# A change to a kernel

A Trainium2 kernel in raw Bass. Each change is traced through the code before it is run; then its result is given, and at the end why.

## The inputs

From the reference program:

~~~python
D_MODEL = 1024
BATCH = 1
SEQ = 256
DEPTH = 1
GRID_W = 64
CTX_LEN = 256
EPS = 1e-6
RET_HEADS = 4
RET_QK_DIM = 128
RET_V_DIM = 256
RET_QK_WIDTH = RET_HEADS * RET_QK_DIM
RET_V_WIDTH = RET_HEADS * RET_V_DIM
RET_CHUNK = 128
ROPE_BASE = 10000.0
HY_WIDTH = 512
HY_SHORT = 3
HY_POS_DIM = 33
HY_BANDS = (HY_POS_DIM - 1) // 2
HY_FFN = 64
HY_DECAY_TARGET = 1e-2
HY_FAST_PCT = 0.3
HY_SLOW_PCT = 1.5
N_GROUPS = 4
EXPERTS_PER_GROUP = 8
N_EXPERTS = N_GROUPS * EXPERTS_PER_GROUP
TOP_K = 2
EXPERT_HIDDEN = 512
MOE_BLOCK = 128
IN_WIDTH = 2 * RET_QK_WIDTH + 2 * RET_V_WIDTH + 3 * HY_WIDTH + 2 * D_MODEL
IN_SPLITS = (RET_QK_WIDTH, 2 * RET_QK_WIDTH, 2 * RET_QK_WIDTH + RET_V_WIDTH, 2 * RET_QK_WIDTH + 2 * RET_V_WIDTH, 2 * RET_QK_WIDTH + 2 * RET_V_WIDTH + 3 * HY_WIDTH, 2 * RET_QK_WIDTH + 2 * RET_V_WIDTH + 3 * HY_WIDTH + D_MODEL)
DEPTH_2 = 2
GROUP_W = D_MODEL // N_GROUPS
HEAD_DIM = 64
N_HEADS = GROUP_W // HEAD_DIM
NA_WIN_ROWS = 8
NA_WIN_COLS = 16
def setup_inputs(seed=0):
    out = dict(first_inputs(seed))
    for name, value in second_inputs(seed + 1).items():
        if name != "x":
            out[name + "_2"] = value
    return out
def setup_inputs(seed=0):
    import zlib
    import numpy as np
    out = dict(_drawn_inputs(seed))
    spreads = {}
    factors = {'norm1_g': 3.118,
     'norm2_g': 2.702,
     'b_in': 4.908,
     'hy_conv_b': 6.227,
     'hy_ffn_b1': 8.0,
     'hy_ffn_freq': 7.681,
     'hy_ffn_b2': 8.0,
     'router_group_b': 8.0,
     'router_expert_b': 7.102,
     'norm1_g_2': 8.0,
     'norm2_g_2': 4.669,
     'na_rpb_2': 59.807,
     'sgu_ln_g_2': 8.0,
     'sgu_ln_b_2': 8.0,
     'sgu_b_2': 8.0,
     'diff_lq1_2': 8.0,
     'diff_lk1_2': 8.0,
     'diff_lq2_2': 8.0,
     'diff_lk2_2': 8.0,
     'diff_subln_g_2': 64.0,
     'final_g_2': 9.064}
    for name, (base, spread) in spreads.items():
        noise = np.random.default_rng([zlib.crc32(name.encode()), seed]).standard_normal(out[name].shape)
        drawn = base * np.exp(spread * noise) if base else spread * noise
        out[name] = jnp.asarray(drawn.astype(out[name].dtype))
    for name, factor in factors.items():
        out[name] = (out[name] * factor).astype(out[name].dtype)
    return out
~~~

## The kernel

This version passes the check below. Parts that the changes do not touch are left out, as marked.

~~~python
from contextlib import ExitStack, contextmanager
import math
import numpy as np
import concourse.bass as bass
from concourse import mybir
F32 = mybir.dt.float32
ALU = mybir.AluOpType
ACT = mybir.ActivationFunctionType
AX_X = mybir.AxisListType.X
P = 128
D = 1024
DT = D // P
T = 256
TT = T // P
# ... lines 15 to 25 left out
GROUPS = 4
PER_GROUP = 8
EXPERTS = GROUPS * PER_GROUP
HIDDEN = 512
HT = HIDDEN // P
CAP = 32
QUAD = 4
QUADS = EXPERTS // QUAD
IN_W = 2 * QK_W + 2 * V_W + 3 * HY + 2 * D
LAYERS = 2
GW = 256
HD = 64
# ... lines 38 to 56 left out
    out, at = {}, 0
# ... lines 58 to 61 left out
def build(nc, a, out):
    ctx = ExitStack()
    with ctx:
        def sem(name):
            return ctx.enter_context(nc.semaphore(name))
        def sb(name, shape, scope=ctx):
            return scope.enter_context(nc.sbuf_tensor(name, shape, F32))
        bank = [ctx.enter_context(nc.psum_tensor(f"bank{i}", [P, 512], F32)) for i in range(8)]
# ... lines 70 to 79 left out
        at = {}
# ... lines 81 to 171 left out
        def load_ahead(sp, last, upto=None):
# ... lines 173 to 182 left out
        sems = {"act_order": sem("act_order"), "dve_order": sem("dve_order")}
# ... lines 184 to 186 left out
        def S(name):
            if name not in sems:
                if spare:
                    sems[name] = spare.pop()
                else:
                    sems[name] = sem(f"signal{made[0]}")
                    made[0] += 1
                counts[name] = 0
            return sems[name]
        @contextmanager
        def stage():
            with nc.Block() as block:
                if retired:
                    @block.gpsimd
                    def _(pool):
                        for s in retired:
                            pool.sem_clear(s)
                yield block
            settled.update(freed)
            spare.extend(retired)
            retired.clear()
            for name in [n for n in sems if not n.endswith("_order")]:
                retired.append(sems.pop(name))
        def in_turn(eng, order):
            def step(ins, name=order):
                s = S(name)
                ins.then_inc(s, 1)
                counts[name] += 1
                eng.wait_ge(s, counts[name])
            return step
        def all_of(eng, *instructions, order="dve_order"):
            for ins in instructions:
                ins.then_inc(sems[order], 1)
                counts[order] += 1
            eng.wait_ge(sems[order], counts[order])
        col_at, n_cols = offsets(COLS)
        row_at, n_rows = offsets(ROWS)
        row2_at, n_rows2 = offsets(ROWS2)
# ... lines 225 to 229 left out
        xT = sb("xT", [P, DT, T])
        cT = sb("cT", [P, DT, T])
        hT = sb("hT", [P, DT, 2 * T])
        tmp = sb("tmp", [P, DT, 2 * T])
        conds = sb("conds", [P, DT, 4])
        cond_pair = sb("cond_pair", [P, 2, DT, 32])
        ones = sb("ones", [P, P])
        eps = sb("eps", [P, 1])
        rstd = sb("rstd", [P, 2 * T])
        mods = [sb(f"mod{i}", [P, 48, 2]) for i in range(1 + LAYERS)]
        mod = mods[0]
        gain = sb("gain", [P, DT, 2])
        base = sb("base", [P, n_base])
        router_b = sb("router_b", [P, GROUPS + EXPERTS])
        ident = base[:, 0:P]
        def C0(name, n=None):
            o, w = base_at[name]
            return base[:, o:o + (w if n is None else n)]
        def col(name, i=0, n=1):
            return cols[:, col_at[name][0] + i:col_at[name][0] + i + n]
# ... lines 250 to 278 left out
            def act(self, act, c):
                act.wait_ge(S(self.chunk), c + 1)
                if c >= self.depth:
                    act.wait_ge(S(self.turns), c - self.depth + 1)
                nc.scalar.copy(self.part[c % self.depth], self.sums[c % self.depth][:, :]).then_inc(S(self.parted), 1)
            def dve(self, dve, c):
                for n in ([c - 1] if c >= 1 else []) + ([c] if c == len(self.jobs) - 1 else []):
                    dve.wait_ge(S(self.turns), n + 1)
                    sums = self.turned[n % self.depth][:, :].rearrange("p (j g c) -> p j c g", j=4, g=4)[:, :, 0:2, :]
                    nc.vector.tensor_reduce(self.jobs[n][1], sums, AX_X, ALU.add).then_inc(S(self.added), 1)
            def load(self, sp):
                load_ahead(sp, self.jobs[-1][0])
        def four_of(name, mod, first, pair):
            first_chunk = at[name][0]
            where = at[name] if isinstance(at[name], list) else [first_chunk + n for n in range(4)]
            return [(where[n], mod[:, 4 * (first + n):4 * (first + n) + 4, :], pair) for n in range(4)]
        def add_ada_bias(mod, lo, hi, bias):
            return nc.vector.tensor_tensor(mod[:, lo:hi, :], mod[:, lo:hi, :],
                                           bias.rearrange("p (i a) -> p i a", a=1).to_broadcast([P, hi - lo, 2]), ALU.add)
# ... lines 298 to 305 left out
        def biased(dst, b, func=ACT.Identity):
            return ("s", lambda e, p: e.activation(dst, p, func, bias=b))
        x_tokens = lambda k: hT[:, k, 0:T]
        xs, cs = slice(0, T), slice(T, 2 * T)
        with ExitStack() as b1:
# ... lines 311 to 333 left out
            with ExitStack() as br:
# ... lines 335 to 338 left out
                with ExitStack() as qkv:
# ... lines 340 to 497 left out
                        def _(sp):
                            sp.dma_start(hy_w1, a["hy_w1"]).then_inc(S("mlp_loaded"), 16)
                            sp.dma_start(feats, a["feats"]).then_inc(S("mlp_loaded"), 16)
                            sp.dma_start(hy_w2, a["hy_w2"]).then_inc(S("mlp_loaded"), 16)
                            sp.dma_start(hy_vec, a["hy_vec"]).then_inc(S("mlp_loaded"), 16)
                            load_ahead(sp, -1, 1)
                            sp.dma_start(xT[:, :, :], a["xT"]).then_inc(S("x_loaded"), 16)
                            load_ahead(sp, -1, ADA0)
                            load_ahead(sp, at["ada"][0], in0[0] + 1)
                            sp.dma_start(cT[:, :, :], a["ctxT"]).then_inc(S("ctx_loaded"), 16)
                            sp.dma_start(c1[:, :], a["const1"]).then_inc(S("const_loaded"), 16)
                            sp.dma_start(rows[:, 0:QK_W + V_W], a["rows"][:, 0:QK_W + V_W].to_broadcast([P, QK_W + V_W]))\
                                .then_inc(S("rows_loaded"), 16)
                            sp.dma_start(early[:, 0:2 * 512], a["early"][:, 0:2 * 512]).then_inc(S("early_loaded"), 16)
                            load_ahead(sp, max(t[0] for t in tiles))
# ... lines 513 to 555 left out
                                all_of(dve, *[nc.vector.tensor_scalar(D_of(h), two_tiles(E1("after")), log_g[:, h:h + 1], None,
                                                                      ALU.mult) for h in range(HEADS)])
# ... lines 558 to 711 left out
                    with stage() as block:
# ... lines 713 to 839 left out
                        def _(sp):
                            load_ahead(sp, at["ret_o"][0] + 1)
                            sp.wait_ge(S("mix_tile"), MIX)
                            sp.dma_start(cT[:, :, :], a["ctx2T"]).then_inc(S("ctx_loaded"), 16)
                            load_ahead(sp, at["out"][0] + 1)
                        @block.vector
                        def _(dve):
# ... lines 847 to 950 left out
                        def _(act):
# ... lines 952 to 956 left out
                            for t in range(TT):
                                act.wait_ge(S("z_turned"), t + 1)
                                nc.scalar.copy(zt[:, t, :], bank[4 + t][:, :]).then_inc(S("zt_ready"), 1)
                            ada.act(act, 0)
                            for n in range(2 * HEADS):
# ... lines 962 to 964 left out
                                nc.scalar.copy(ST[:, n, :], bank[4 + n % 2][:, 0:VD]).then_inc(S("state_out"), 1)
                            ada.act(act, 1)
                            for n in range(4):
                                act.wait_ge(S("z_spec"), n + 1)
                                nc.scalar.copy((ZR, ZR, ZS, ZS)[n][:, n % 2, :], bank[n][:, :]).then_inc(S("z_spec_out"), 1)
# ... lines 970 to 977 left out
                            for h in range(HEADS):
# ... lines 979 to 982 left out
                                nc.scalar.copy(src, bank[h][:, :].rearrange("p (a t) -> p a t", a=2)).then_inc(S("ret_out"), 1)
# ... lines 984 to 996 left out
                            for i in range(4):
                                act.wait_ge(S("out_added"), i + 1)
                                nc.scalar.activation(tmp[:, i, cs], xT[:, i, :], ACT.Square).then_inc(S("x_sq"), 1)
# ... lines 1000 to 1002 left out
                            for k in range(DT):
                                act.wait_ge(S("ctx_unit"), k + 1)
                                nc.scalar.activation(hT[:, k, cs], hT[:, k, cs], ACT.Identity, bias=mods[1][:, k, 1:2])
                                if k % 2 == 1:
                                    i = 4 + k // 2
                                    act.wait_ge(S("out_added"), i + 1)
                                    nc.scalar.activation(tmp[:, i, cs], xT[:, i, :], ACT.Square).then_inc(S("x_sq"), 1)
# ... lines 1010 to 1012 left out
        with ExitStack() as b2:
            c2 = sb("c2", [P, n_c2], b2)
            sgu_b = sb("sgu_b", [P, LAYERS, 2, P], b2)
            sgu_w = sb("sgu_w", [P, LAYERS, 4, P], b2)
# ... lines 1017 to 1019 left out
            rows2 = sb("rows2", [P, n_rows2], b2)
            weight = sb("weight", [P, TT, EXPERTS], b2)
            chosen = sb("chosen", [P, TT, EXPERTS], b2)
            over = sb("over", [P, TT, EXPERTS], b2)
            flag = sb("flag", [P, 1], b2)
            flag_i = b2.enter_context(nc.sbuf_tensor("flag_i", [P, 1], mybir.dt.int32))
# ... lines 1026 to 1029 left out
            def row2(name, i=0, n=None):
                o, w = row2_at[name]
                return rows2[:, o + i:o + i + (w if n is None else n)]
            def C2(name, i=0, n=None):
                o, w = c2_at[name]
                return c2[:, o + i:o + i + (w if n is None else n)]
            lam_init = [0.8 - 0.6 * math.exp(-0.3 * l) for l in range(LAYERS)]
            beside_experts = b2.enter_context(ExitStack())
            work = sb("ctx_work", [P, 16, T], beside_experts)
# ... lines 1039 to 1073 stand in the diff
            prob = [work[:, 10:12, :], work[:, 0:2, :]]
            probT = work[:, 12:16, :].rearrange("p (m j) t -> p m j t", m=2)
            sq_c = work[:, 0:8, :]
            yT_c = tmp[:, 0:4, :].rearrange("p a (b t) -> p (a b) t", t=T)
            spec_c = tmp[:, 4:6, :]
            lnsq_c = tmp[:, 6, :].rearrange("p (n c) -> p n c", n=TT)
# ... lines 1080 to 1109 left out
            def ctx_pe(pe, g, i):
# ... lines 1111 to 1182 left out
            def ctx_act(act, g, i):
# ... lines 1184 to 1227 left out
            def ctx_dve(dve, g, i):
                tt, ts = nc.vector.tensor_tensor, nc.vector.tensor_scalar
# ... lines 1230 to 1326 left out
            def attend_dve(dve, s):
                if s < UNITS:
                    for m in range(2):
                        dve.wait_ge(K("score"), 2 * s + m + 1)
                        nc.vector.tensor_reduce(stat[:, s % 2, 0, m:m + 1], score_bank(s, m),
                                                AX_X, ALU.min).then_inc(K("max"), 1)
# ... lines 1333 to 1381 left out
            def ctx_act_beside(act, g, n):
# ... lines 1383 to 1389 left out
                if g == 5 and n == 3:
                    act.wait_ge(K("dsum"), 1)
                    nc.scalar.activation(dsq_c, bank[4][:, :], ACT.Sqrt, bias=eps[:, 0:1]).then_inc(K("droot"), 1)
# ... lines 1393 to 1396 left out
                if g == CTX_FF1 - 1 and n == 2:
                    for k in range(DT):
                        act.wait_ge(K("n2_unit"), k + 1)
                        nc.scalar.activation(hT[:, k, cs], hT[:, k, cs], ACT.Identity, bias=mods[1][:, 24 + k, 1:2])\
                            .then_inc(K("h2"), 1)
            def ctx_dve_beside(dve, g, n):
# ... lines 1403 to 1413 left out
                if g == CTX_FF1 - 1 and n == 1:
                    all_of(dve, nc.vector.scalar_tensor_tensor(
                        out=gain[:, :, 1:2], in0=mods[1][:, 32:40, 1:2], scalar=1.0,
                        in1=col("norm2_g_2", 0, 8).rearrange("p (k a) -> p k a", a=1), op0=ALU.add, op1=ALU.mult))
                    dve.wait_ge(K("n2_root"), 1)
                    all_of(dve, nc.vector.reciprocal(rstd[:, cs], rstd[:, cs]))
                    for k in range(DT):
# ... lines 1421 to 1584 stand in the diff
                    return {1: (0, 1), 3: (2, 3)}.get(i, ())
                with stage() as block:
                    @block.tensor
                    def _(pe):
# ... lines 1589 to 1626 left out
                        def scatter(q, half_d):
                            if half_d == 0:
                                pe.wait_ge(S("moe_y"), 2 * q + 2)
                                pe.wait_ge(S("moe_rows"), 2 * min(q + 1, QUADS - 1) + 2)
                            for k in range(4 * half_d, 4 * half_d + 4):
                                if k >= 4 and k % 2 == 0:
                                    pe.wait_ge(S("moe_added"), DT * q + k - 2)
                                mm = pe.matmul(side[(k // 2) % 2][:, (k % 2) * T:(k % 2 + 1) * T], yb[:, k * P:(k + 1) * P],
# ... lines 1635 to 1640 stand in the diff
                                ctx_pe(pe, 3 * q, i)
                                if q >= 1 and i < 2:
                                    scatter(q - 1, i)
                                if q < QUADS:
# ... lines 1645 to 1658 left out
                            for i in range(4):
# ... lines 1660 to 1662 left out
                                if i == 1 and q + 1 < QUADS:
# ... lines 1664 to 1666 left out
                                for n in pieces_after(i):
                                    down_piece(q, n)
# ... lines 1669 to 1680 stand in the diff
                                ctx_act(act, 3 * q, i)
                                if q < QUADS:
                                    for n in pieces_after(i):
                                        ctx_act_beside(act, 3 * q, n)
                            if q == QUADS:
# ... lines 1686 to 1692 left out
                            for i in range(4):
                                ctx_act(act, 3 * q + 2, i)
                                if i == 0:
                                    act.wait_ge(S("moe_turn"), q + 1)
                                    nc.scalar.copy(hidT, four(up[0])).then_inc(S("moe_hidT"), 1)
# ... lines 1698 to 1702 left out
                            nc.scalar.copy(yb[:, 0:512], up[1][:, :]).then_inc(S("moe_y"), 1)
                    @block.vector
                    def _(dve):
                        def rows(q):
                            dve.wait_ge(S("moe_gather"), 2 * q + 2)
                            nc.vector.tensor_copy(rowsT[:, 4:8, :], four(side[1])).then_inc(S("moe_rows"), 1)
                        def add(q, half_d):
                            for k in range(4 * half_d, 4 * half_d + 4):
                                dve.wait_ge(S("moe_scatter"), DT // 2 * q + k // 2 + 1)
                                nc.vector.scalar_tensor_tensor(out=xT[:, k, :],
# ... lines 1713 to 1718 stand in the diff
                                ctx_dve(dve, 3 * q, i)
                                if q >= 1 and i < 2:
                                    add(q - 1, i)
                                if q < QUADS:
# ... lines 1723 to 1740 left out
                            nc.vector.tensor_copy(yb[:, 512:1024], up[0][:, :]).then_inc(S("moe_y"), 1)
            beside_experts.close()
            with ExitStack() as s:
# ... lines 1744 to 1753 left out
                with stage() as block:
                    ov_pe, ov_load = S("over_pe"), S("over_loaded")
                    @block.sync
                    def _(sp):
                        with if_over(sp):
                            with sp.Fori(0, QUADS) as q:
                                for x in range(QUAD):
                                    sp.wait_ge(ov_pe, (q * QUAD + x) * STEPS + 1)
                                    for m in range(3):
                                        dst = w2_all if m == 2 else w13[:, m, :]
                                        v = a[EXPERT_W[m]][bass.ds(q, 1), :, :, x * HIDDEN:(x + 1) * HIDDEN]
                                        sp.dma_start(dst.rearrange("p (n c) -> p n c", n=8),
                                                     v.rearrange("a n p c -> p (a n) c")).then_inc(ov_load, 16)
                    @block.tensor
                    def _(pe):
# ... lines 1769 to 1800 left out
                    def _(act):
                        with if_over(act):
                            with act.Fori(0, QUADS) as q:
                                for x in range(QUAD):
                                    e = q * QUAD + x
                                    act.wait_ge(ov_pe, e * STEPS + 2)
                                    nc.scalar.copy(wrow[:, :], bank[4][:, 0:T]).then_inc(S("over_row"), 1)
                                    for h in range(HT):
                                        act.wait_ge(ov_pe, e * STEPS + (3 + h))
                                        act.wait_ge(S("over_hid"), e * HT + (h + 1))
                                        nc.scalar.activation(silu[:, h % 2, :], bank[6 + h % 2][:, 0:T], ACT.Silu)\
                                            .then_inc(S("over_act"), 1)
                    @block.vector
                    def _(dve):
# ... lines 1815 to 1837 left out
            W = sb("second_work", [P, FT, T], second)
# ... lines 1839 to 1849 left out
            ada_part = [W[:, i:i + 2, :].rearrange("p a t -> p (a t)") for i in (28, 30)]
# ... lines 1851 to 1882 left out
            with stage() as block:
                @block.tensor
                def _(pe):
                    def in_tile(l, n):
# ... lines 1887 to 1900 left out
                        dst = in_bank(l, n)[:, 0:T]
# ... lines 1902 to 2100 left out
                def _(sp):
                    def load_biases(l):
                        for h in range(HEADS):
                            for r in range(4):
                                sp.dma_start(biases[(r % 2) * GRID_W:(r % 2 + 1) * GRID_W, 2 * h + r // 2, :],
                                             a["rpb"][l, h, :, 7 - r:11 - r, :].rearrange("q i c -> q (i c)"))\
                                    .then_inc(S("biases_loaded"), 16)
                    load_biases(0)
                    load_ahead(sp, at["ff1_0"][0] - 1)
                    sp.wait_ge(S("exp"), 2 * UNITS)
                    load_biases(1)
                    load_ahead(sp, at["ff2_1"][0] + 15)
                    store(sp)
# ... lines 2114 to 2415 left out
    ident = np.eye(P, dtype=f32)
# ... lines 2417 to 2420 left out
        part = u // (2 * n_freq)
        v = u % (2 * n_freq)
        first = v < n_freq
# ... lines 2424 to 2461 left out
    c2 = {
        "swap": swap2, "cos": cos2, "sin": sin2,
        "token_dft": tile(np.concatenate([np.cos(a1), np.sin(a1)], 1)),
        "channel_dft": np.concatenate([blk(np.cos(a2)), -blk(np.sin(a2))], 1),
        "window": np.where(inside, 0.0, -1e30), "head_mean": np.kron(np.eye(2), np.ones((HD, HD))) / HD,
    }
# ... lines 2468 to 2483 left out
    base, const1, early, const2, feats = constants()
# ... lines 2485 to 2500 left out
    sgu_b = x["sgu_b_2"].reshape(LAYERS, 2, 2, P).transpose(2, 0, 1, 3)
# ... lines 2502 to 2529 left out
~~~

## The check

Each version is built for the chip and then run in the instruction-level simulator with its race detector on. The run must end, and the outputs must be finite and agree with the reference within bounds. A version can fail by a data race, a semaphore race, a deadlock, NaN or inf, wrong values, a read of memory that it has not written, or a refusal by the build. The simulator fills memory that was never written with NaN and refuses most reads of bytes that still belong to an earlier tile. The race detector takes semaphore waits and drains, with what follows from them, as order. Queue order serves between TensorE's matmuls and transposes, except in the row-tile case below; on another engine it does not order a compute instruction's write after an earlier compute instruction's read, whatever the distance. It also counts as data races, when nothing orders them, two engines on one PSUM bank and 32-partition quadrant, reads included; two matmuls from different row tiles of one tiling mode into one bank and quadrant; and two Pool instructions in which different Q7 cores both read or both write the same 16 partitions, the cores being counted from each operand's start partition. A wait on an engine's compute instruction covers its earlier compute instructions. Most reads of SBUF or PSUM bytes last written under another tensor's name are refused, padding included.

## Change 1, to the kernel above

~~~diff
--- before.py
+++ after.py
@@ -1039,35 +1039,11 @@
             stat = sb("ctx_stat", [P, 2, 3, 2], beside_experts)
             lnst_c = sb("ctx_lnst", [P, TT, 2], beside_experts)
             gl_c = sb("ctx_gl", [P, 1], beside_experts)
-            routing = beside_experts.enter_context(ExitStack())
-            router = sb("router", [P, DT, GROUPS + EXPERTS], routing)
             kept = {}
             def K(name):
                 if name not in kept:
                     kept[name] = sem("ctx_" + name)
                 return kept[name]
-            with stage() as block:
-                @block.vector
-                def _(dve):
-                    all_of(dve, nc.vector.reciprocal(rstd[:, xs], rstd[:, xs]))
-                    for k in range(DT):
-                        nc.vector.scalar_tensor_tensor(out=hT[:, k, xs], in0=xT[:, k, :], scalar=gain[:, k, 0:1],
-                                                       in1=rstd[:, xs], op0=ALU.mult, op1=ALU.mult)\
-                            .then_inc(S("n2_unit"), 1)
-                @block.scalar
-                def _(act):
-                    for k in range(DT):
-                        act.wait_ge(S("n2_unit"), k + 1)
-                        nc.scalar.activation(hT[:, k, xs], hT[:, k, xs], ACT.Identity, bias=mods[0][:, 24 + k, 0:1])
-                @block.sync
-                def _(sp):
-                    sp.dma_start(router[:, :, :], a["router_w"]).then_inc(K("router"), 16)
-                    sp.dma_start(rows2[:, :], a["rows2"].to_broadcast([P, n_rows2])).then_inc(K("tables"), 16)
-                    sp.dma_start(c2[:, :], a["const2"]).then_inc(K("tables"), 16)
-                    for h in range(2):
-                        sp.dma_start(sgu_b[h * HD:(h + 1) * HD, :, :, :], a["sgu_b"][h:h + 1].to_broadcast([HD, LAYERS, 2, P]))\
-                            .then_inc(K("tables"), 16)
-                    sp.dma_start(sgu_w[:, :, :, :], a["sgu_wT"]).then_inc(K("tables"), 16)
             IN_TILE, OUT_TILE, FF1_TILE, FF2_TILE = 0, 18, 26, 58
             aT_c, naq_c, dfq_c = work[:, 0:2, :], work[:, 2:4, :], work[:, 4:6, :]
             su_c, sv_c = work[:, 6:8, :], work[:, 8:10, :]
@@ -1421,164 +1397,31 @@
                         nc.vector.scalar_tensor_tensor(out=hT[:, k, cs], in0=cT[:, k, :], scalar=gain[:, k, 1:2],
                                                        in1=rstd[:, cs], op0=ALU.mult, op1=ALU.mult)\
                             .then_inc(K("n2_unit"), 1)
-            with ExitStack() as s:
-                L = sb("L", [P, TT, GROUPS + EXPERTS], s)
-                small = sb("small", [P, TT, 16], s)
-                wide4 = [sb(f"wide4_{i}", [P, TT, GROUPS], s) for i in range(3)]
-                wide32 = [sb(f"wide32_{i}", [P, TT, EXPERTS], s) for i in range(4)]
-                ada = Modulations(four_of("ada2_router", mods[1], 8, 1), bank[2:4], bank[4:6], [tmp[:, 0, :], tmp[:, 1, :]],
-                                  ident)
-                with stage() as block:
-                    @block.tensor
-                    def _(pe):
-                        pe.wait_ge(K("router"), 16)
-                        for t in range(TT):
-                            for k in range(DT):
-                                mm = pe.matmul(bank[t][:, 0:36], hT[:, k, t * P:(t + 1) * P], router[:, k, :],
-                                               start=k == 0, stop=k == DT - 1)
-                            mm.then_inc(S("logits"), 1)
-                        for n in range(4):
-                            ada.pe(pe, n)
-                        for n in range(4):
-                            ctx_pe(pe, -1, n)
-                    @block.sync
-                    def _(sp):
-                        ada.load(sp)
-                        sp.wait_ge(K("tables"), 80)
-                    @block.scalar
-                    def _(act):
-                        do = in_turn(act, "act_order")
-                        act.wait_ge(S("group_shifted"), 1)
-                        do(nc.scalar.activation(wide4[2][:, :, :], wide4[0][:, :, :], ACT.Exp), "group_exp")
-                        for n in range(4):
-                            ada.act(act, n)
-                        act.wait_ge(S("top_gap"), 1)
-                        do(nc.scalar.activation(small[:, :, 6:7], small[:, :, 5:6], ACT.Exp), "gap_exp")
-                        for n in range(4):
-                            ctx_act(act, -1, n)
-                    @block.vector
-                    def _(dve):
-                        do = in_turn(dve, "dve_order")
-                        tt, ts = nc.vector.tensor_tensor, nc.vector.tensor_scalar
-                        sc = lambda i: small[:, :, i:i + 1]
-                        w4 = lambda x: x.to_broadcast([P, TT, GROUPS])
-                        w32 = lambda x: x.to_broadcast([P, TT, EXPERTS])
-                        iota = lambda n: C0("iota", n).rearrange("p (a e) -> p a e", a=1).to_broadcast([P, TT, n])
-                        reduce = nc.vector.tensor_reduce
-                        def first_where_max(x, best, first, hot, hot2, n, wn):
-                            do(reduce(best, x, AX_X, ALU.max))
-                            do(tt(hot, x, wn(best), ALU.is_equal))
-                            do(ts(hot, hot, -100.0, 100.0, ALU.mult, ALU.add))
-                            do(tt(hot2, hot, iota(n), ALU.add))
-                            do(reduce(first, hot2, AX_X, ALU.min))
-                            do(tt(hot, hot2, wn(first), ALU.is_equal))
-                        for t in range(TT):
-                            dve.wait_ge(S("logits"), t + 1)
-                            do(tt(L[:, t, :], bank[t][:, 0:36], router_b[:, :], ALU.add))
-                        g = L[:, :, 0:GROUPS]
-                        first_where_max(g, sc(0), sc(1), wide4[1][:, :, :], wide4[2][:, :, :], GROUPS, w4)
-                        do(tt(wide4[0][:, :, :], g, w4(sc(0)), ALU.subtract), "group_shifted")
-                        dve.wait_ge(S("group_exp"), 1)
-                        do(reduce(sc(2), wide4[2][:, :, :], AX_X, ALU.add))
-                        do(nc.vector.reciprocal(sc(2), sc(2)))
-                        one1, one2, E, U = [w[:, :, :] for w in wide32]
-                        for t in range(TT):
-                            do(nc.vector.tensor_copy(U[:, t, :].rearrange("p (g e) -> p g e", g=GROUPS),
-                                                     wide4[1][:, t, :].rearrange("p (g a) -> p g a", a=1)
-                                                     .to_broadcast([P, GROUPS, PER_GROUP])))
-                        ada.dve(dve, 1)
-                        do(tt(E, L[:, :, GROUPS:GROUPS + EXPERTS], U, ALU.mult))
-                        do(ts(U, U, 1e30, -1e30, ALU.mult, ALU.add))
-                        do(tt(E, E, U, ALU.add))
-                        first_where_max(E, sc(3), sc(1), one1, U, EXPERTS, w32)
-                        ada.dve(dve, 2)
-                        do(ts(U, one1, -2e30, None, ALU.mult))
-                        do(tt(E, E, U, ALU.add))
-                        first_where_max(E, sc(4), sc(1), one2, U, EXPERTS, w32)
-                        do(tt(sc(5), sc(4), sc(3), ALU.subtract), "top_gap")
-                        ada.dve(dve, 3)
-                        dve.wait_ge(S("gap_exp"), 1)
-                        do(ts(sc(7), sc(6), 1.0, None, ALU.add))
-                        do(nc.vector.reciprocal(sc(7), sc(7)))
-                        do(tt(sc(7), sc(7), sc(2), ALU.mult))
-                        do(tt(sc(8), sc(7), sc(6), ALU.mult))
-                        do(tt(chosen[:, :, :], one1, one2, ALU.add))
-                        do(tt(one1, one1, w32(sc(7)), ALU.mult))
-                        do(tt(one2, one2, w32(sc(8)), ALU.mult))
-                        do(tt(weight[:, :, :], one1, one2, ALU.add))
-                        dve.wait_ge(S("ada_added"), 4)
-                        add_ada_bias(mods[1], 16, 48, col("ada_b_2", 16, 32))
-            routing.close()
             NS = QUAD * CAP
             with ExitStack() as s:
                 h_tok = sb("h_tok", [P, TT, D], s)
                 pick = sb("pick", [P, TT, EXPERTS * CAP], s)
                 spread = sb("spread", [P, QUADS, T], s)
-                with ExitStack() as s3:
-                    rank = sb("rank", [P, TT, EXPERTS], s3)
-                    picked_w = tmp[:, 0:4, :].rearrange("p (t a) c -> p t (a c)", t=TT)
-                    with stage() as block:
-                        @block.tensor
-                        def _(pe):
-                            for n in range(4):
-                                t, h = divmod(n, 2)
-                                for j in range(4):
-                                    mm = pe.transpose(bank[n][:, j * P:(j + 1) * P], hT[:, 4 * h + j, t * P:(t + 1) * P],
-                                                      ident)
-                                mm.then_inc(S("tok_turned"), 1)
-                            pe.matmul(bank[4][:, 0:32], C0("before"), chosen[:, 0, :], start=True, stop=True)
-                            pe.matmul(bank[4][:, 32:64], ones[:, :], chosen[:, 0, :], start=True, stop=False)
-                            pe.matmul(bank[4][:, 32:64], C0("before"), chosen[:, 1, :], start=False, stop=True)
-                            pe.matmul(bank[4][:, 64:96], ones[:, :], chosen[:, 0, :], start=True, stop=False)
-                            pe.matmul(bank[4][:, 64:96], ones[:, :], chosen[:, 1, :], start=False, stop=True)\
-                                .then_inc(S("ranked"), 1)
-                            pe.wait_ge(S("picked"), 1)
-                            for n in range(QUADS // 2):
-                                if n >= 3:
-                                    pe.wait_ge(S("spread_out"), n - 2)
-                                for j in range(2):
-                                    for t in range(TT):
-                                        mm = pe.transpose(bank[5 + n % 3][:, j * T + t * P:j * T + (t + 1) * P],
-                                                          picked_w[:, t, (2 * n + j) * NS:(2 * n + j + 1) * NS], ident)
-                                mm.then_inc(S("spread_turned"), 1)
-                        @block.scalar
-                        def _(act):
-                            for n in range(4):
-                                act.wait_ge(S("tok_turned"), n + 1)
-                                nc.scalar.copy(h_tok[:, n // 2, (n % 2) * 512:(n % 2 + 1) * 512], bank[n][:, :])
-                            for n in range(QUADS // 2):
-                                act.wait_ge(S("spread_turned"), n + 1)
-                                nc.scalar.copy(spread[:, 2 * n:2 * n + 2, :],
-                                               bank[5 + n % 3][:, :].rearrange("p (j t) -> p j t", j=2))\
-                                    .then_inc(S("spread_out"), 1)
-                        @block.vector
-                        def _(dve):
-                            do = in_turn(dve, "dve_order")
-                            tt, ts = nc.vector.tensor_tensor, nc.vector.tensor_scalar
-                            dve.wait_ge(S("ranked"), 1)
-                            r = rank[:, :, :]
-                            do(nc.vector.scalar_tensor_tensor(out=r, in0=bank[4][:, 0:64].rearrange("p (t e) -> p t e", t=TT),
-                                                              scalar=1.0, in1=chosen[:, :, :], op0=ALU.add, op1=ALU.mult))
-                            do(ts(r, r, -1.0, None, ALU.add))
-                            do(ts(over[:, :, :], r, float(CAP), None, ALU.is_ge))
-                            do(tt(over[:, :, :], over[:, :, :], weight[:, :, :], ALU.mult))
-                            do(nc.vector.tensor_reduce(flag[:, :], bank[4][:, 64:96], AX_X, ALU.max))
-                            do(ts(flag[:, :], flag[:, :], float(CAP), None, ALU.is_gt))
-                            do(nc.vector.tensor_copy(flag_i[:, :], flag[:, :]))
-                            for t in range(TT):
-                                dst = pick[:, t, :].rearrange("p (e c) -> p e c", c=CAP)
-                                w = picked_w[:, t, :].rearrange("p (e c) -> p e c", c=CAP)
-                                row_no = C0("iota").rearrange("p (a c) -> p a c", a=1).to_broadcast([P, EXPERTS, CAP])
-                                per_e = lambda x: x[:, t, :].rearrange("p (e a) -> p e a", a=1).to_broadcast([P, EXPERTS, CAP])
-                                do(tt(dst, row_no, per_e(rank), ALU.is_equal))
-                                i = tt(w, dst, per_e(weight), ALU.mult)
-                                do(i, "picked") if t == 1 else do(i)
                 rowsT = sb("rowsT", [P, DT, NS], s)
                 hid = sb("moe_hidden", [P, HIDDEN], s)
                 hidT = hid[:, :].rearrange("p (h c) -> p h c", h=HT)
                 yb = sb("yb", [P, D], s)
                 up = bank[0:2]
                 side = bank[2:4]
+                router = yb[:, 0:DT * (GROUPS + EXPERTS)].rearrange("p (k n) -> p k n", n=GROUPS + EXPERTS)
+                slots = rowsT[:, :, :].rearrange("p k c -> p (k c)")
+                def scratch(at, *shape):
+                    n = math.prod(shape)
+                    return slots[:, at:at + n].rearrange("p (t c) -> p t c", t=TT)
+                L = scratch(0, TT, GROUPS + EXPERTS)
+                small = scratch(72, TT, 16)
+                wide4 = [scratch(104 + 8 * i, TT, GROUPS) for i in range(3)]
+                wide32 = [scratch(128 + 64 * i, TT, EXPERTS) for i in range(4)]
+                rank = scratch(384, TT, EXPERTS)
+                picked_w = tmp[:, 0:4, :].rearrange("p (t a) c -> p t (a c)", t=TT)
+                logits = tmp[0:GROUPS + EXPERTS, 4, 0:T]
+                ada = Modulations(four_of("ada2_router", mods[1], 8, 1), bank[2:4], bank[4:6], [tmp[:, 0, :], tmp[:, 1, :]],
+                                  ident)
                 def four(b):
                     return b[:, :].rearrange("p (k c) -> p k c", k=4)
                 def pieces_after(i):
@@ -1635,6 +1478,54 @@
                                                spread[:, q, :], start=True, stop=True)
                                 if k % 2 == 1:
                                     mm.then_inc(S("moe_scatter"), 1)
+                        ada.pe(pe, 0)
+                        ada.pe(pe, 1)
+                        pe.wait_ge(S("router_loaded"), 16)
+                        for k in range(DT):
+                            pe.wait_ge(S("h"), k + 1)
+                            mm = pe.matmul(bank[0][0:GROUPS + EXPERTS, 0:T], router[:, k, :], hT[:, k, xs], start=k == 0,
+                                           stop=k == DT - 1)
+                        mm.then_inc(S("logits"), 1)
+                        ada.pe(pe, 2)
+                        pe.wait_ge(S("logits_out"), 1)
+                        for t in range(TT):
+                            mm = pe.transpose(bank[1][:, t * 36:(t + 1) * 36], logits[:, t * P:(t + 1) * P], ident[0:36, 0:36])
+                        mm.then_inc(S("logits_turned"), 1)
+                        ada.pe(pe, 3)
+                        for n in range(4):
+                            t, h = divmod(n, 2)
+                            if n == 1:
+                                pe.wait_ge(S("logits_read"), TT)
+                            if n >= 2:
+                                pe.wait_ge(S("ada_part"), 4)
+                            for j in range(4):
+                                mm = pe.transpose(bank[n][:, j * P:(j + 1) * P], hT[:, 4 * h + j, t * P:(t + 1) * P], ident)
+                            mm.then_inc(S("tok_turned"), 1)
+                        for n in range(2):
+                            ctx_pe(pe, -1, n)
+                        pe.wait_ge(S("ada_added"), 4)
+                        pe.wait_ge(S("chosen"), 1)
+                        pe.matmul(bank[4][:, 0:32], C0("before"), chosen[:, 0, :], start=True, stop=True)
+                        pe.matmul(bank[4][:, 32:64], ones[:, :], chosen[:, 0, :], start=True, stop=False)
+                        pe.matmul(bank[4][:, 32:64], C0("before"), chosen[:, 1, :], start=False, stop=True)
+                        pe.matmul(bank[4][:, 64:96], ones[:, :], chosen[:, 0, :], start=True, stop=False)
+                        pe.matmul(bank[4][:, 64:96], ones[:, :], chosen[:, 1, :], start=False, stop=True)\
+                            .then_inc(S("ranked"), 1)
+                        for n in range(2, 4):
+                            ctx_pe(pe, -1, n)
+                        pe.wait_ge(S("flagged"), 1)
+                        for n in range(QUADS // 2):
+                            pe.wait_ge(S("picked"), n // 2 + 1)
+                            if n >= 2:
+                                pe.wait_ge(S("spread_out"), n - 1)
+                            for j in range(2):
+                                for t in range(TT):
+                                    mm = pe.transpose(bank[4 + n % 2][:, j * T + t * P:j * T + (t + 1) * P],
+                                                      picked_w[:, t, (2 * n + j) * NS:(2 * n + j + 1) * NS], ident)
+                            mm.then_inc(S("spread_turned"), 1)
+                        pe.wait_ge(S("tok_out"), 4)
+                        pe.wait_ge(S("spread_out"), QUADS // 2)
+                        pe.wait_ge(K("tables"), 80)
                         gather(0)
                         for q in range(QUADS + 1):
                             for i in range(4):
@@ -1669,12 +1560,45 @@
                                     ctx_pe_beside(pe, 3 * q + 2, n)
                     @block.sync
                     def _(sp):
+                        sp.dma_start(rows2[:, :], a["rows2"].to_broadcast([P, n_rows2])).then_inc(K("tables"), 16)
+                        sp.dma_start(c2[:, :], a["const2"]).then_inc(K("tables"), 16)
+                        for h in range(2):
+                            sp.dma_start(sgu_b[h * HD:(h + 1) * HD, :, :, :],
+                                         a["sgu_b"][h:h + 1].to_broadcast([HD, LAYERS, 2, P])).then_inc(K("tables"), 16)
+                        sp.dma_start(sgu_w[:, :, :, :], a["sgu_wT"]).then_inc(K("tables"), 16)
                         load_ahead(sp, expert_end - 1)
                     @block.scalar
                     def _(act):
                         def rows(q):
                             act.wait_ge(S("moe_gather"), 2 * q + 1)
                             nc.scalar.copy(rowsT[:, 0:4, :], four(side[0])).then_inc(S("moe_rows"), 1)
+                        act.dma_start(router[:, :, :], a["router_w"]).then_inc(S("router_loaded"), 16)
+                        do = in_turn(act, "act_order")
+                        for k in range(DT):
+                            act.wait_ge(S("n2_unit"), k + 1)
+                            nc.scalar.activation(hT[:, k, xs], hT[:, k, xs], ACT.Identity, bias=mods[0][:, 24 + k, 0:1])\
+                                .then_inc(S("h"), 1)
+                        ada.act(act, 0)
+                        ada.act(act, 1)
+                        act.wait_ge(S("logits"), 1)
+                        nc.scalar.copy(logits, bank[0][0:GROUPS + EXPERTS, 0:T]).then_inc(S("logits_out"), 1)
+                        ada.act(act, 2)
+                        act.wait_ge(S("group_shifted"), 1)
+                        do(nc.scalar.activation(wide4[2], wide4[0], ACT.Exp), "group_exp")
+                        ada.act(act, 3)
+                        for n in range(4):
+                            act.wait_ge(S("tok_turned"), n + 1)
+                            nc.scalar.copy(h_tok[:, n // 2, (n % 2) * 512:(n % 2 + 1) * 512], bank[n][:, :])\
+                                .then_inc(S("tok_out"), 1)
+                        act.wait_ge(S("top_gap"), 1)
+                        do(nc.scalar.activation(small[:, :, 6:7], small[:, :, 5:6], ACT.Exp), "gap_exp")
+                        for n in range(4):
+                            ctx_act(act, -1, n)
+                        for n in range(QUADS // 2):
+                            act.wait_ge(S("spread_turned"), n + 1)
+                            nc.scalar.copy(spread[:, 2 * n:2 * n + 2, :],
+                                           bank[4 + n % 2][:, :].rearrange("p (j t) -> p j t", j=2)).then_inc(S("spread_out"), 1)
+                        act.wait_ge(S("flagged"), 1)
                         rows(0)
                         for q in range(QUADS + 1):
                             for i in range(4):
@@ -1713,6 +1637,81 @@
                                                                in0=side[(k // 2) % 2][:, (k % 2) * T:(k % 2 + 1) * T],
                                                                scalar=mods[0][:, 40 + k, 0:1], in1=xT[:, k, :],
                                                                op0=ALU.mult, op1=ALU.add).then_inc(S("moe_added"), 1)
+                        do = in_turn(dve, "dve_order")
+                        tt, ts = nc.vector.tensor_tensor, nc.vector.tensor_scalar
+                        sc = lambda i: small[:, :, i:i + 1]
+                        w4 = lambda x: x.to_broadcast([P, TT, GROUPS])
+                        w32 = lambda x: x.to_broadcast([P, TT, EXPERTS])
+                        iota = lambda n: C0("iota", n).rearrange("p (a e) -> p a e", a=1).to_broadcast([P, TT, n])
+                        reduce = nc.vector.tensor_reduce
+                        def first_where_max(x, best, first, hot, hot2, n, wn):
+                            do(reduce(best, x, AX_X, ALU.max))
+                            do(tt(hot, x, wn(best), ALU.is_equal))
+                            do(ts(hot, hot, -100.0, 100.0, ALU.mult, ALU.add))
+                            do(tt(hot2, hot, iota(n), ALU.add))
+                            do(reduce(first, hot2, AX_X, ALU.min))
+                            do(tt(hot, hot2, wn(first), ALU.is_equal))
+                        do(nc.vector.reciprocal(rstd[:, xs], rstd[:, xs]))
+                        for k in range(DT):
+                            nc.vector.scalar_tensor_tensor(out=hT[:, k, xs], in0=xT[:, k, :], scalar=gain[:, k, 0:1],
+                                                           in1=rstd[:, xs], op0=ALU.mult, op1=ALU.mult)\
+                                .then_inc(S("n2_unit"), 1)
+                        ada.dve(dve, 1)
+                        dve.wait_ge(S("logits_turned"), 1)
+                        for t in range(TT):
+                            do(tt(L[:, t, :], bank[1][:, t * 36:(t + 1) * 36], router_b[:, :], ALU.add), "logits_read")
+                        g = L[:, :, 0:GROUPS]
+                        first_where_max(g, sc(0), sc(1), wide4[1], wide4[2], GROUPS, w4)
+                        do(tt(wide4[0], g, w4(sc(0)), ALU.subtract), "group_shifted")
+                        ada.dve(dve, 2)
+                        one1, one2, E, U = wide32
+                        for t in range(TT):
+                            do(nc.vector.tensor_copy(U[:, t, :].rearrange("p (g e) -> p g e", g=GROUPS),
+                                                     wide4[1][:, t, :].rearrange("p (g a) -> p g a", a=1)
+                                                     .to_broadcast([P, GROUPS, PER_GROUP])))
+                        do(tt(E, L[:, :, GROUPS:GROUPS + EXPERTS], U, ALU.mult))
+                        do(ts(U, U, 1e30, -1e30, ALU.mult, ALU.add))
+                        do(tt(E, E, U, ALU.add))
+                        first_where_max(E, sc(3), sc(1), one1, U, EXPERTS, w32)
+                        do(ts(U, one1, -2e30, None, ALU.mult))
+                        do(tt(E, E, U, ALU.add))
+                        first_where_max(E, sc(4), sc(1), one2, U, EXPERTS, w32)
+                        do(tt(chosen[:, :, :], one1, one2, ALU.add), "chosen")
+                        do(tt(sc(5), sc(4), sc(3), ALU.subtract), "top_gap")
+                        ada.dve(dve, 3)
+                        dve.wait_ge(S("group_exp"), 1)
+                        do(reduce(sc(2), wide4[2], AX_X, ALU.add))
+                        do(nc.vector.reciprocal(sc(2), sc(2)))
+                        dve.wait_ge(S("ranked"), 1)
+                        do(nc.vector.scalar_tensor_tensor(out=rank, in0=bank[4][:, 0:64].rearrange("p (t e) -> p t e", t=TT),
+                                                          scalar=1.0, in1=chosen[:, :, :], op0=ALU.add, op1=ALU.mult))
+                        do(ts(rank, rank, -1.0, None, ALU.add))
+                        per_e = lambda x: x.rearrange("p (e a) -> p e a", a=1).to_broadcast([P, EXPERTS, CAP])
+                        row_no = C0("iota").rearrange("p (a c) -> p a c", a=1).to_broadcast([P, EXPERTS, CAP])
+                        for t in range(TT):
+                            do(tt(pick[:, t, :].rearrange("p (e c) -> p e c", c=CAP), row_no, per_e(rank[:, t, :]), ALU.is_equal))
+                        dve.wait_ge(S("gap_exp"), 1)
+                        do(ts(sc(7), sc(6), 1.0, None, ALU.add))
+                        do(nc.vector.reciprocal(sc(7), sc(7)))
+                        do(tt(sc(7), sc(7), sc(2), ALU.mult))
+                        do(tt(sc(8), sc(7), sc(6), ALU.mult))
+                        do(tt(one1, one1, w32(sc(7)), ALU.mult))
+                        do(tt(one2, one2, w32(sc(8)), ALU.mult))
+                        do(tt(weight[:, :, :], one1, one2, ALU.add))
+                        do(ts(over[:, :, :], rank, float(CAP), None, ALU.is_ge))
+                        do(nc.vector.tensor_reduce(flag[:, :], bank[4][:, 64:96], AX_X, ALU.max), "flagged")
+                        for h in range(2):
+                            for t in range(TT):
+                                e = slice(h * EXPERTS // 2, (h + 1) * EXPERTS // 2)
+                                part = lambda x: x[:, t, :].rearrange("p (e c) -> p e c", c=CAP)[:, e, :]
+                                i = tt(part(picked_w), part(pick), per_e(weight[:, t, :])[:, e, :], ALU.mult)
+                            i.then_inc(S("picked"), 1)
+                        do(tt(over[:, :, :], over[:, :, :], weight[:, :, :], ALU.mult))
+                        do(ts(flag[:, :], flag[:, :], float(CAP), None, ALU.is_gt))
+                        do(nc.vector.tensor_copy(flag_i[:, :], flag[:, :]))
+                        dve.wait_ge(S("ada_added"), 4)
+                        do(add_ada_bias(mods[1], 16, 48, col("ada_b_2", 16, 32)))
+                        dve.wait_ge(K("tables"), 80)
                         rows(0)
                         for q in range(QUADS + 1):
                             for i in range(4):
~~~

### Trace

1. Hunks in order.
 - Hunk 1 drops the `router` tensor and the norm-2 stage (reciprocal of `rstd`, `n2_unit`, ACT bias, DMAs for the router and tables).
 - Hunk 2 drops the routing and ranking stages. It maps `router` onto `yb`, the scratch onto `rowsT`, `logits` onto `tmp[0:36, 4, 0:T]`, and creates `ada` on banks 2:4 and 4:6.
 - Hunk 3 puts the PE prologue before `gather(0)`: banks 0 to 5, and `ctx_pe(pe, -1, n)`.
 - Hunk 4 moves five table DMAs to SP, and the router load plus copies and exponentials to ACT.
 - Hunk 5 puts the DVE routing, ranking and picking before `rows(0)`.

2. Scratch extents. `rowsT` has 8*128 = 1024 columns. L takes 0..71, `small` 72..103, `wide4` 104..127, `wide32` 128..383, `rank` 384..447. There is no overlap and the name is one tensor. `router` takes 288 of `yb`'s 1024 columns. The lasting tensors are those of the earlier version, without `rank`, so space does not grow.

3. Does `rows(0)` overwrite live scratch? ACT writes `rowsT[:, 0:4, :]`, columns 0..511. It first passes `act.wait_ge(S("flagged"), 1)`. Before the flagged reduce, DVE has issued every use of `rank`, `small` and `wide32`, each under `do`. After it only `pick`, `weight`, `over`, `flag` and `mods[1]` are used. DVE's own `rows(0)` starts at column 512. Closed by the `flagged` wait.

4. Router bytes. ACT issues `act.dma_start(router...)` with 16; PE waits `router_loaded` 16 before the matmul. `yb` is next written through `moe_y`, which follows PE signals issued after the logits matmul. A DMA from ACT is a legal HWDGE load.

5. Norm unit. DVE reciprocal under `do`, then eight writes of `hT[:, k, xs]` with `n2_unit`. ACT waits k+1 and rewrites in place with `h`; PE waits `h` k+1 for k = 0, 3, 7. The later transposes of `hT` follow `h` = 8. Closed.

6. Logits shape. Stationary `router[:, k, :]` is [128, 36], moving is [128, 256], output is [36, 256] in bank 0. ACT copies partitions 0..35 into `logits`; PE waits `logits_out`. The transposes take [36, 128] with `ident[0:36, 0:36]` into [128, 36] columns 0..35 and 36..71 of bank 1. All start at partition 0, so one row tile serves. `picked_w` is `tmp[:, 0:4, :]` and the `ada` parts are `tmp` 0 and 1, so row 4 is apart from both.

7. Banks 0 to 3. Transpose n=0 into bank 0 follows `logits_out`. n=1 into bank 1 waits `logits_read` TT = 2, which the two named DVE adds reach. n=2 and 3 into banks 2 and 3 wait `ada_part` 4. `gather(0)` waits `tok_out` 4. The class that increments the `ada` part count is left out, so the spelling of that name is not visible; `ada_added` is used likewise by both versions.

8. Is there a cycle through `ada`? The `pe` method is left out; the printed act and dve methods show the waits. ACT order: eight h units, act(0), act(1), logits copy, act(2), group exp, act(3). act(2) needs `turns` 1 and act(3) needs `turns` 2. DVE dve(1) needs turn 1, dve(2) turn 2, dve(3) turns 3 and 4. The group exp before act(3) needs `group_shifted`, which needs `logits_turned`, issued before `ada.pe(pe, 3)`; between those DVE steps there is no further PE demand. dve(2) stands after `group_shifted`, needing only turn 2. If each `pe` call turns the preceding chunk, and the last call turns both, as the dve method suggests, all of these advance.

9. Are `tmp` 0 and 1 still being read when DVE writes `picked_w`? dve(3) with c = 3 waits `turns` 3 and then 4, so every transpose out of the parts has finished. Closed.

10. Banks 4 and 5. The ranking matmuls wait `ada_added` 4, so both turned banks have been read. They also wait `chosen` 1. Groups in bank 4 run one after another, each finished before the next start flag clears bits, which the Trainium skill's PSUM page requires when a later matmul of that group would add to its sum. DVE waits `ranked`, then reads columns 0:64 and 64:96; `flagged` is on the last read. PE waits `flagged` before spread transposes.

11. Spread loop. n=0 uses bank 4, n=1 bank 5. n=2 waits `spread_out` 1, n=3 waits 2. `picked` 1 serves n=0 and 1, quads 0..3, columns 0..511 = experts 0..15, which is h=0 over both t. `picked` 2 serves n=2 and 3. The increment sits on the t=1 instruction and covers t=0. Closed.

12. Can `ctx_pe(pe, -1, n)` meet bank 4 or 5? The context body is left out. In the old order it also ran directly after `ada.pe(pe, 3)`, with DVE's last reads of banks 4 and 5 pending, so no new early overlap with `ada` is shown. Its new neighbours are the ranking writes and DVE reads of bank 4 around n = 2 and 3; the printed lines do not name its banks. The call also stood beside routing that had not waited for `tables`.

13. ACT against PE: ACT runs the `tok_turned` copies, then waits `top_gap`, then all four `ctx_act`. `top_gap` comes on DVE after `chosen` and before dve(3), so it does not need `ranked`. PE's ctx 0 and 1 precede ranking, which needs only `ada_added` and `chosen`. DVE then waits `ranked`, later `gap_exp`, which ACT gives before its ctx calls. `spread_turned` follows ctx 3. No cycle appears.

14. Tables. rows2, c2, two `sgu_b` halves and `sgu_w` make 5*16 = 80. PE and DVE wait 80 before the main loop. ACT has no such wait, but its `rows(0)` waits `moe_gather` 1, incremented by PE after its wait. Closed by that transitive order.

15. Weak spot on DVE itself: the four `picked_w` writes carry no `do`. They read finished `pick` and `weight`, which DVE does not rewrite behind them here. The next users of `tmp[0:4]` come after PE's `spread_turned` and ACT's `spread_out` 4, awaited before `gather(0)`.

16. Routing arithmetic. The `sc(2)` reduction moved after dve(3); `sc(7)` is multiplied by `sc(2)` later, so the value is there. `weight` is formed before `picked_w` and before `over` is multiplied. `flag` is thresholded after `flagged`. `mods[1]` 16:48 gets its bias after `ada_added` 4, under `do`, before DVE's context work, whose signals gate ACT's use of column 24+k.

17. Weighing: no certain fault is met. What remains unseen is the `ada_part` name, the `pe` method of `ada` and the banks of the -1 context group. The riskiest new access is `rows(0)` on ACT over scratch columns 0..447, closed by `act.wait_ge(S("flagged"), 1)`. The forecast is a pass.

Verdict before the run: it passes the check (chance of passing: 80 in 100).

### Result

The version passed the check. It also gave the right result on a Trainium2 chip.

## Why change 1 passed

A near version failed with a data race:

~~~text
RaceCondition: Single-core race (core 0)
WRITE(rowsT) without proper synchronization with prior op READ(rowsT) which is DVE instruction #351, but this WRITE is only synchronized with DVE instructions through #350.
Prior Instruction I-5667 : DVE TensorScalarPtr out=[dt.float32@over_set:[[64, 128], [1, 64]]] in=[dt.float32@rowsT_set+384:[[1024, 128], [1, 64]], 32] op0=AluOpType.is_ge reverse0=False op1=AluOpType.bypass reverse1=False apply_transpose=False is_tensor_scalar_addr=False is_scalar_tensor_tensor=False is_tensor_tensor_scan=False negate_second_output=False  update:S[dve_order]++1
[cut]
~~~

From that version to this one:

~~~diff
--- before.py
+++ after.py
@@ -1599,4 +1599,5 @@
                             nc.scalar.copy(spread[:, 2 * n:2 * n + 2, :],
                                            bank[4 + n % 2][:, :].rearrange("p (j t) -> p j t", j=2)).then_inc(S("spread_out"), 1)
+                        act.wait_ge(S("flagged"), 1)
                         rows(0)
                         for q in range(QUADS + 1):
@@ -1698,4 +1699,5 @@
                         do(tt(one2, one2, w32(sc(8)), ALU.mult))
                         do(tt(weight[:, :, :], one1, one2, ALU.add))
+                        do(ts(over[:, :, :], rank, float(CAP), None, ALU.is_ge))
                         do(nc.vector.tensor_reduce(flag[:, :], bank[4][:, 64:96], AX_X, ALU.max), "flagged")
                         for h in range(2):
@@ -1705,5 +1707,4 @@
                                 i = tt(part(picked_w), part(pick), per_e(weight[:, t, :])[:, e, :], ALU.mult)
                             i.then_inc(S("picked"), 1)
-                        do(ts(over[:, :, :], rank, float(CAP), None, ALU.is_ge))
                         do(tt(over[:, :, :], over[:, :, :], weight[:, :, :], ALU.mult))
                         do(ts(flag[:, :], flag[:, :], float(CAP), None, ALU.is_gt))
~~~

`rowsT` is now both routing scratch and the gather target. ACT's `rows(0)` writes `rowsT[:, 0:4, :]`, columns 0 to 511, while `rank` sits at columns 384 to 447, so every DVE read of `rank` must be ordered before that write.

The line that settles it is `do(ts(over[:, :, :], rank, float(CAP), None, ALU.is_ge))`. It now stands before the reduce that carries `"flagged"`, and no scratch is touched after it. ACT waits `act.wait_ge(S("flagged"), 1)` before `rows(0)`.

The near version had that comparison after the `picked_w` writes. Its message shows this pair, with the writer's own line cut: the read at `rowsT_set+384`, DVE instruction #351, against a write ordered only through #350, which matches the last `picked` increment. The chain runs from `picked` through PE's transposes to ACT, and the comparison came after it.

`flagged` precedes `picked` on DVE, and PE waits for both before `gather(0)`, which `rows(0)` waits on. By the check's rule that order follows from waits, the added ACT wait repeats an order already held; moving the read is the effective edit. The ACT wait alone was not run. The rule comes from the check, applied by the message: a write by one engine after another engine's read needs a wait or a drain, with what follows from them, that covers the earlier read.

The version also gave the right result on the chip.

The trace in hindsight. The forecast was right. Step 3 decided it: every use of `rank` precedes `flagged`, and ACT's write follows. Its list is incomplete: "only `pick`, `weight`, `over`, `flag` and `mods[1]` are used" omits `picked_w`, `flag_i` and `cols`, none of which lies in `rowsT`, so the conclusion stands. The scratch columns of step 2, the `picked` and `spread_out` counts of step 11 and the 80 of step 14 recount correctly. Step 5 lists the `h` waits for k = 0, 3 and 7 only, while the code waits `pe.wait_ge(S("h"), k + 1)` at every k, which orders no less. Step 7 calls the class that increments the part count left out, but its `act` method is printed with `.then_inc(S(self.parted), 1)`; only the name behind `self.parted` is not shown.

Step 7 (the `ada_part` name), step 8 (the `pe` method) and step 12 (the banks of the -1 context group) rested on left-out lines. The pass settles these for the simulator's check, and the right chip result agrees.

To carry over. When scratch is laid over a buffer that a later phase fills from another engine, find the last use of each scratch piece and check that the signal leading to the fill is on that use or on a later compute instruction of the same engine, or follows a wait or drain that covers it.
